# A change to a kernel

A Trainium2 kernel in Tile. Each change is traced through the code before it is run; then its result is given, and at the end why.

## The inputs

From the reference program:

~~~python
D_MODEL = 2048
BATCH = 1
SEQ = 512
DEPTH = 1
POOL_WINDOWS = (2, 4, 8, 16)
POOL_GROUPS = 4
POOL_GROUP_DIM = D_MODEL // 16
POOL_WIDTH = POOL_GROUPS * POOL_GROUP_DIM
GDN_HEAD_DIM = 128
GDN_HEADS = (3 * D_MODEL // 8) // GDN_HEAD_DIM
GDN_WIDTH = GDN_HEADS * GDN_HEAD_DIM
GDN_CONV = 4
GDN_CHUNK = 64
LRU_BLOCK_DIM = 128
LRU_WIDTH = D_MODEL - POOL_WIDTH - GDN_WIDTH
LRU_BLOCKS = LRU_WIDTH // LRU_BLOCK_DIM
LRU_CONV = 4
LRU_C = 8.0
IN_SIZES = (POOL_WIDTH, GDN_WIDTH, GDN_WIDTH, GDN_WIDTH, GDN_WIDTH, GDN_HEADS, GDN_HEADS, LRU_WIDTH, LRU_WIDTH)
IN_COLS = POOL_WIDTH + 4 * GDN_WIDTH + 2 * GDN_HEADS + 2 * LRU_WIDTH
D_FF = 3 * D_MODEL
FFN_CONV = 3
EPS = 1e-6
kernel_name = 'hymba_pool_gdn_rglru_convffn'
_drawn_inputs = setup_inputs
def setup_inputs(seed: int = 0) -> dict:
    key = jax.random.key(seed)
    ks = jax.random.split(key, 24)
    f32 = jnp.float32
    L = DEPTH
    nrm = lambda k, shape, sc: jax.random.normal(k, shape, f32) * sc
    gain = lambda k, shape: 1.0 + 0.02 * jax.random.normal(k, shape, f32)
    dt = jnp.exp(jax.random.uniform(ks[8], (L, GDN_HEADS), f32, np.log(1e-3), np.log(1e-1)))
    a0 = jax.random.uniform(ks[17], (L, LRU_WIDTH), f32, 0.9, 0.999) ** (1.0 / LRU_C)
    return {
        'x': nrm(ks[0], (BATCH, SEQ, D_MODEL), 1.0),
        'norm1_w': gain(ks[1], (L, D_MODEL)),
        'w_in': nrm(ks[2], (L, D_MODEL, IN_COLS), D_MODEL ** -0.5),
        'pool_w': nrm(ks[3], (L, POOL_GROUPS, POOL_GROUP_DIM, POOL_GROUP_DIM), POOL_GROUP_DIM ** -0.5),
        'pool_b': nrm(ks[4], (L, POOL_GROUPS, POOL_GROUP_DIM), 0.01),
        'pool_scale': 0.5 + 0.05 * jax.random.normal(ks[5], (L, POOL_WIDTH), f32),
        'gdn_conv_w': nrm(ks[6], (L, GDN_CONV, 3 * GDN_WIDTH), GDN_CONV ** -0.5),
        'gdn_a_log': jnp.log(jax.random.uniform(ks[7], (L, GDN_HEADS), f32, 1.0, 16.0)),
        'gdn_dt_bias': dt + jnp.log(-jnp.expm1(-dt)),
        'gdn_norm_w': gain(ks[9], (L, GDN_HEAD_DIM)),
        'lru_conv_w': nrm(ks[10], (L, LRU_CONV, LRU_WIDTH), LRU_CONV ** -0.5),
        'lru_conv_b': nrm(ks[11], (L, LRU_WIDTH), 0.01),
        'lru_wa': nrm(ks[12], (L, LRU_BLOCKS, LRU_BLOCK_DIM, LRU_BLOCK_DIM), LRU_BLOCK_DIM ** -0.5),
        'lru_ba': nrm(ks[13], (L, LRU_WIDTH), 0.01),
        'lru_wx': nrm(ks[14], (L, LRU_BLOCKS, LRU_BLOCK_DIM, LRU_BLOCK_DIM), LRU_BLOCK_DIM ** -0.5),
        'lru_bx': nrm(ks[15], (L, LRU_WIDTH), 0.01),
        'lru_lambda': jnp.log(a0 / (1.0 - a0)),
        'w_out': nrm(ks[16], (L, D_MODEL, D_MODEL), D_MODEL ** -0.5),
        'norm2_w': gain(ks[18], (L, D_MODEL)),
        'ffn_up': nrm(ks[19], (L, D_MODEL, 2 * D_FF), D_MODEL ** -0.5),
        'ffn_conv_w': nrm(ks[20], (L, FFN_CONV, D_FF), FFN_CONV ** -0.5),
        'ffn_down': nrm(ks[21], (L, D_FF, D_MODEL), D_FF ** -0.5),
        'final_norm_w': gain(ks[22], (D_MODEL,)),
    }
def setup_inputs(seed=0):
    import zlib
    import numpy as np
    out = dict(_drawn_inputs(seed))
    spreads = {}
    factors = {'norm1_w': 3.662,
     'pool_b': 64.0,
     'gdn_norm_w': 6.837,
     'lru_conv_b': 2.936,
     'lru_ba': 64.0,
     'lru_bx': 64.0,
     'norm2_w': 11.508,
     'final_norm_w': 7.944,
     'pool_scale': 6.437}
    for name, (base, spread) in spreads.items():
        noise = np.random.default_rng([zlib.crc32(name.encode()), seed]).standard_normal(out[name].shape)
        drawn = base * np.exp(spread * noise) if base else spread * noise
        out[name] = __import__('jax').numpy.asarray(drawn.astype(out[name].dtype))
    for name, factor in factors.items():
        out[name] = (out[name] * factor).astype(out[name].dtype)
    return out
~~~

## The kernel

This version passes the check below.

~~~python
from contextlib import ExitStack
import numpy as np
import concourse.bass as bass
import concourse.tile as tile
from concourse import mybir
F32 = mybir.dt.float32
F32R = mybir.dt.float32r
I32 = mybir.dt.int32
AF = mybir.ActivationFunctionType
ALU = mybir.AluOpType
AX = mybir.AxisListType
PSUM = bass.MemoryType.PSUM
DRAM = bass.MemoryType.DRAM
P = 128
S = 512
D = 2048
KT = D // P
NC = S // P
H = 6
NB = 6
NG = 4
WINS = (2, 4, 8, 16)
NFF = 48
EPS = 1e-6
NT = 11
NW = 4
_W = [("gcw", 72), ("lcw", 24), ("lcb", 6), ("lba", 6), ("lbx", 6), ("lam", 6), ("pb", 4), ("psc", 4),
      ("gnw", 1), ("fcw", 144), ("n1", 16), ("n2", 16), ("nf", 16)]
COL = {}
_o = 0
for _n, _w in _W:
    COL[_n] = _o
    _o += _w
NPRM = _o
U0, Q0, K0, V0, Z0, A0, XR0, GR0 = 0, 512, 1280, 2048, 2816, 3584, 3596, 4364
COL0 = {"u": U0, "q": Q0, "k": K0, "v": V0, "z": Z0, "xr": XR0, "gr": GR0}
ORDER = []
for _p in (0, 2, 4):
    ORDER += [("k", _p), ("k", _p + 1), ("q", _p), ("q", _p + 1), ("xr", _p), ("gr", _p),
              ("v", _p), ("v", _p + 1), ("xr", _p + 1), ("gr", _p + 1)]
ORDER += [("z", _h) for _h in range(H)] + [("u", _g) for _g in range(NG)]
UNITS = [(_k, _i, COL0[_k] + P * _i) for _k, _i in ORDER]
NU = len(UNITS)
KORDER = [4 + i for i in range(12)] + [0, 1, 2, 3]
G = 2
T_R, T_S, T_T, T_L = 0.216, 0.218, 0.109, 0.858
INV_WAIT = 14.0
DOWN_GAP = 1.2
ND = 4
MANUAL = {mybir.EngineType.PE}
def bc(ap, n):
    return ap.unsqueeze(2).broadcast_to([ap.shape[0], ap.shape[1], n])
class Body:
    def __init__(self, tc, io):
        self.tc, self.nc, self.io = tc, tc.nc, io
        self.now, self.cos, self.polling = 0.0, [], False
    def spawn(self, gen):
        self.cos.append([self.now, gen])
        self.poll()
    def poll(self):
        if self.polling:
            return
        self.polling = True
        for co in list(self.cos):
            if co[0] <= self.now and co in self.cos:
                try:
                    d = next(co[1])
                    co[0] = self.now + d
                except StopIteration:
                    self.cos.remove(co)
        self.polling = False
    def step(self, dt):
        self.now += dt
        self.poll()
    def ensure(self, cond):
        while not cond():
            self.now = max(self.now, min(c[0] for c in self.cos))
            self.poll()
    def mm_s(self, out, lhsT, rhs):
        self.nc.tensor.matmul(out, lhsT, rhs, start=True, stop=True)
        self.now += T_S
    def tr_s(self, out, in_):
        self.nc.tensor.transpose(out, in_, self.ident)
        self.now += T_T
    def rsqrt(self, out, a, tag, n, iters=3):
        nc = self.nc
        y = self.sm.tile([P, n], F32, tag=f"rs_y{n}", name=f"{tag}_y", bufs=3)
        t = self.sm.tile([P, n], F32, tag=f"rs_t{n}", name=f"{tag}_t", bufs=3)
        nc.vector.tensor_scalar(t.bitcast(I32), a.bitcast(I32), 1, None, op0=ALU.logical_shift_right)
        nc.vector.tensor_scalar(y.bitcast(I32), t.bitcast(I32), -1, 0x5F3759DF, op0=ALU.mult, op1=ALU.add)
        for i in range(iters):
            nc.vector.scalar_tensor_tensor(out=t, in0=y, scalar=-0.5, in1=y, op0=ALU.mult, op1=ALU.mult)
            nc.vector.tensor_tensor(out=t, in0=t, in1=a, op=ALU.mult)
            nc.vector.scalar_tensor_tensor(out=out if i == iters - 1 else y, in0=t, scalar=1.5, in1=y,
                                           op0=ALU.add, op1=ALU.mult)
    def softplus(self, pool, out, x, n, tag, sign=1.0):
        nc = self.nc
        ab = pool.tile([P, n], F32, tag=f"{tag}a", name=f"{tag}_abs")
        u = pool.tile([P, n], F32, tag=f"{tag}u", name=f"{tag}_u")
        s = pool.tile([P, n], F32, tag=f"{tag}s", name=f"{tag}_s")
        z = pool.tile([P, n], F32, tag=f"{tag}z", name=f"{tag}_z")
        nc.vector.tensor_scalar(ab, x, -1.0, None, op0=ALU.mult)
        nc.vector.tensor_tensor(out=u, in0=ab, in1=x, op=ALU.min)
        nc.scalar.activation(u, u, AF.Exp)
        nc.vector.tensor_scalar(s, u, 2.0, None, op0=ALU.add)
        nc.vector.reciprocal(s, s)
        nc.vector.tensor_tensor(out=s, in0=s, in1=u, op=ALU.mult)
        nc.vector.tensor_tensor(out=z, in0=s, in1=s, op=ALU.mult)
        nc.vector.memset(u, 1.0 / 17.0)
        for k in (15, 13, 11, 9, 7, 5, 3, 1):
            nc.vector.tensor_tensor(out=u, in0=u, in1=z, op=ALU.mult)
            nc.vector.tensor_scalar(u, u, 1.0 / k, None, op0=ALU.add)
        nc.vector.tensor_tensor(out=u, in0=u, in1=s, op=ALU.mult)
        nc.vector.tensor_scalar(ab, x, sign, 0.0, op0=ALU.mult, op1=ALU.max)
        nc.vector.scalar_tensor_tensor(out=out, in0=u, scalar=2.0, in1=ab, op0=ALU.mult, op1=ALU.add)
    def token_rstd(self, ssum, pool, tag, out):
        nc = self.nc
        n = ssum.shape[1] // P
        pt = self.aux.tile([P, S], F32, tag="aux", name=f"ps_{tag}")
        for c in range(n):
            nc.tensor.matmul(pt[:, c:c + 1], ssum[:, c * P:(c + 1) * P], self.ones[:, 0:1], start=True, stop=True)
            self.now += 0.43
        ms = pool.tile([P, n], F32, tag=f"ms{n}", name=f"ms_{tag}")
        nc.vector.tensor_scalar(ms, pt[:, 0:n], 1.0 / D, EPS, op0=ALU.mult, op1=ALU.add)
        rt = pool.tile([P, n], F32, tag=f"rt{n}", name=f"rt_{tag}")
        self.rsqrt(rt, ms, tag, n)
        yield 3.5
        ps = self.aux.tile([P, S], F32, tag="aux", name=f"{tag}_ps")
        for c in range(n):
            self.mm_s(ps[:, c * P:(c + 1) * P], rt[:, c:c + 1].broadcast_to([P, P]), self.ident)
        nc.scalar.copy(out=out, in_=ps[:, 0:n * P])
        self.rtok = rt
    def prep(self, src, name, pre="w"):
        nc = self.nc
        raw = self.wp.tile([P, 1024], F32, tag="raw", name=f"raw_{name}", bufs=3)
        nc.sync.dma_start(out=raw, in_=src)
        pool, n = (self.wp, NW) if pre == "w" else (self.wd, ND)
        hi = pool.tile([P, 1024], F32R, tag=pre + "hi", name=f"hi_{name}", bufs=n)
        lo = pool.tile([P, 1024], F32R, tag=pre + "lo", name=f"lo_{name}", bufs=n)
        nc.scalar.copy(out=hi, in_=raw)
        nc.vector.tensor_tensor(out=lo, in0=raw, in1=hi.bitcast(F32), op=ALU.subtract)
        return hi, lo
    def prep_half(self, src, i, name):
        return self.prep(src[:, 8 * i:8 * i + 8, :].rearrange("p k c -> p (k c)"), f"{name}_{i}")
    def prep_unit(self, src, name):
        return [self.prep_half(src, i, name) for i in range(2)]
    def mm3(self, ps, hi, lo, sl, a, b, start, stop):
        nc = self.nc
        nc.tensor.matmul(ps, hi[:, sl], a, start=start, stop=False)
        nc.tensor.matmul(ps, hi[:, sl], b, start=False, stop=False)
        nc.tensor.matmul(ps, lo[:, sl], a, start=False, stop=stop)
    def gemm(self, units, ah, al, before=None):
        for kt in range(KT):
            if before is not None:
                before(kt)
            sl = slice((kt % 8) * P, (kt % 8) * P + P)
            for ps, wts in units:
                hi, lo = wts[kt // 8]
                self.mm3(ps, hi, lo, sl, ah[kt], al[kt], kt == 0, kt == KT - 1)
                self.step(3 * T_R)
    def prm(self, name, i=0):
        return self.prmt[:, COL[name] + i:COL[name] + i + 1]
    def square_into(self, ssum, x, pool, d, tag, bufs, eng):
        nc = self.nc
        if d == 0:
            nc.scalar.activation(ssum, x, AF.Square)
            return
        sq = pool.tile([P, ssum.shape[1]], F32, tag=tag, name=f"sq{d}", bufs=bufs)
        nc.scalar.activation(sq, x, AF.Square)
        eng.tensor_tensor(out=ssum, in0=ssum, in1=sq, op=ALU.add)
    def split(self, x, n, name, scale=None):
        nc = self.nc
        h = self.ap_.tile([P, S], F32R, tag=f"ah{n}", name=f"{name}h{n}")
        l = self.ap_.tile([P, S], F32R, tag=f"al{n}", name=f"{name}l{n}")
        if scale is None:
            nc.scalar.copy(out=h, in_=x)
            nc.vector.tensor_tensor(out=l, in0=x, in1=h.bitcast(F32), op=ALU.subtract)
        else:
            nc.scalar.activation(h, x, AF.Copy, scale=scale)
            nc.vector.scalar_tensor_tensor(out=l, in0=x, scalar=scale, in1=h.bitcast(F32),
                                           op0=ALU.mult, op1=ALU.subtract)
        return h, l
    def run(self):
        tc, nc, io = self.tc, self.nc, self.io
        with ExitStack() as ctx:
            pool = lambda name, **k: ctx.enter_context(tc.tile_pool(name=name, **k))
            self.cp = cp = pool("const", bufs=1)
            self.sm = pool("small", bufs=1)
            self.wp = pool("wts", bufs=1)
            self.ap_ = pool("acts", bufs=1)
            self.mm = pool("mm", bufs=4, space=PSUM)
            self.aux = pool("aux", bufs=4, space=PSUM)
            self.dr = pool("scratch", bufs=1, space=DRAM)
            ctx.enter_context(tc.manual_schedule(engines=MANUAL))
            self.prmt = cp.tile([P, NPRM], F32, name="prmt")
            cst = cp.tile([P, 4, P], F32, name="cst")
            self.ident, self.upper, self.mask, self.ones = (cst[:, i, :] for i in range(4))
            self.cst = cst
            self.in_phase()
            self.out_phase()
    def psum(self, name):
        return self.mm.tile([P, S], F32, tag="mm", name=name)
    def auxt(self, name):
        return self.aux.tile([P, NC, P], F32, tag="aux", name=name)
    def tmp(self, name, shape=None):
        return self.tp.tile(shape or [P, S], F32, tag="t", name=name, bufs=NT)
    def in_phase(self):
        tc, nc, io = self.tc, self.nc, self.io
        with ExitStack() as ctx:
            pool = lambda name, **k: ctx.enter_context(tc.tile_pool(name=name, **k))
            self.yp = pool("y", bufs=1)
            g1 = self.g1 = pool("g1", bufs=1)
            self.gp = pool("gp", bufs=1)
            self.tp = pool("tp", bufs=1)
            self.hd = {h: {} for h in range(H)}
            self.pr = {p: {} for p in range(H // 2)}
            self.lh, self.y = {}, {}
            self.gates_ready = False
            ah, al = [], []
            wts = {0: [], 1: []}
            wab = g1.tile([P, KT, 12], F32, name="wab")
            wab2 = [self.wp.tile([P, 8, P], F32R, tag="whi", name=f"wab2_{i}", bufs=NW) for i in range(2)]
            ssum = g1.tile([P, S], F32, name="ssum1")
            psab = self.psum("psab")
            first = [self.psum("ps_f0"), self.psum("ps_f1")]
            for t in wab2:
                nc.gpsimd.memset(t[:, :, 24:P].bitcast(F32), 0.0)
            def x_tile(kt):
                xr = self.tmp(f"xraw{kt}")
                nc.sync.dma_start(out=xr, in_=io["xT"][:, kt, :])
                if kt == 0:
                    nc.sync.dma_start(out=self.prmt, in_=io["prm"])
                    nc.sync.dma_start(out=wab, in_=io["w_ab"])
                    for i, t in enumerate(wab2):
                        nc.scalar.copy(out=t[:, :, 0:12], in_=wab[:, 8 * i:8 * i + 8, :])
                        nc.vector.tensor_tensor(out=t[:, :, 12:24], in0=wab[:, 8 * i:8 * i + 8, :],
                                                in1=t[:, :, 0:12].bitcast(F32), op=ALU.subtract)
                h, l = self.split(xr, kt, "x", self.prm("n1", kt))
                ah.append(h)
                al.append(l)
                self.square_into(ssum, xr, self.tp, kt, "t", NT, nc.gpsimd)
            x_tile(0)
            wts[0].append(self.prep_half(io["w_in"][0], 0, "in0"))
            x_tile(1)
            wts[1].append(self.prep_half(io["w_in"][1], 0, "in1"))
            for kt in range(KT):
                if kt + 2 < KT:
                    x_tile(kt + 2)
                if kt == 4:
                    wts[0].append(self.prep_half(io["w_in"][0], 1, "in0"))
                    wts[1].append(self.prep_half(io["w_in"][1], 1, "in1"))
                if kt == 12:
                    nc.sync.dma_start(out=self.cst, in_=io["cst"])
                for t, a in enumerate((ah, al)):
                    nc.tensor.matmul(psab, wab2[kt // 8][:, kt % 8, :], a[kt], start=kt == 0 and t == 0,
                                     stop=kt == KT - 1 and t == 1)
                sl = slice((kt % 8) * P, (kt % 8) * P + P)
                for u in range(2):
                    hi, lo = wts[u][kt // 8]
                    self.mm3(first[u], hi, lo, sl, ah[kt], al[kt], kt == 0, kt == KT - 1)
                self.step(8 * T_R)
            del wts[0], wts[1]
            wts[2] = self.prep_unit(io["w_in"][2], "in2")
            wts[3] = self.prep_unit(io["w_in"][3], "in3")
            self.rstd = g1.tile([P, S], F32, name="rstd1b")
            self.rcnt = g1.tile([P, NG, 16], F32, name="rcnt")
            nc.sync.dma_start(out=self.rcnt, in_=io["rcnt"])
            self.spawn(self.gdn_gates(ssum, psab))
            self.lru_consts()
            self.start(0, first[0])
            self.start(1, first[1])
            out_w = {}
            for n in range(2, NU):
                ps = self.psum(f"ps_u{n}")
                self.gemm([(ps, wts.pop(n))], ah, al)
                if n + 2 < NU:
                    wts[n + 2] = self.prep_unit(io["w_in"][n + 2], f"in{n + 2}")
                else:
                    out_w[n + 2 - NU] = [self.prep_half(io["w_out"][n + 2 - NU], 0, f"o{n + 2 - NU}")]
                self.start(n, ps)
            for d in range(2):
                out_w[d].append(self.prep_half(io["w_out"][d], 1, f"o{d}"))
            self.ah, self.al = [], []
            def take(kt):
                for n in range(len(self.ah), min(KT, kt + 3)):
                    k = KORDER[n]
                    if n > kt and k not in self.y:
                        break
                    self.ensure(lambda: k in self.y)
                    yk = self.y[k]
                    if k >= 10:
                        yk = self.tmp(f"yr{k}")
                        nc.sync.dma_start(out=yk, in_=self.y[k])
                    h, l = self.split(yk, n, "y")
                    self.ah.append(h)
                    self.al.append(l)
            self.first_out = [self.psum(f"ps_o{d}") for d in range(2)]
            self.gemm([(self.first_out[d], out_w[d]) for d in range(2)], self.ah, self.al, before=take)
            assert not self.cos
            self.out_w = [None, None] + [self.prep_unit(io["w_out"][d], f"o{d}") for d in (2, 3)]
    def start(self, n, ps):
        kind, i, _ = UNITS[n]
        if kind in ("k", "q", "v"):
            self.spawn(self.gdn_front(kind, i, ps))
            if kind == "k" and i % 2 == 1:
                self.spawn(self.gdn_pair(i // 2))
            if kind == "v":
                self.spawn(self.gdn_scan(i))
        elif kind == "xr":
            self.spawn(self.lru_front(i, ps))
        elif kind == "gr":
            self.spawn(self.lru_gate(i, ps))
        elif kind == "z":
            self.spawn(self.z_gate(i, ps))
        else:
            self.spawn(self.pool_mixer(i, ps))
    def evac(self, ps, name):
        x1 = self.tmp(f"x1_{name}")
        self.nc.vector.tensor_tensor(out=x1, in0=ps, in1=self.rstd, op=ALU.mult)
        return x1
    def conv(self, x1, out, wname, i, K, bias=None):
        nc = self.nc
        w = lambda k: self.prm(wname, i * K + k)
        if bias is None:
            nc.scalar.activation(out, x1, AF.Copy, scale=w(K - 1))
        else:
            nc.scalar.activation(out, x1, AF.Identity, bias=bias, scale=w(K - 1))
        for d in range(1, K):
            nc.vector.scalar_tensor_tensor(out=out[:, d:], in0=x1[:, :S - d], scalar=w(K - 1 - d), in1=out[:, d:],
                                           op0=ALU.mult, op1=ALU.add)
    def gdn_gates(self, ssum, psab):
        nc, g1, io = self.nc, self.g1, self.io
        n = NC * H
        sel = g1.tile([P, 12], F32, name="sel")
        nc.sync.dma_start(out=sel, in_=io["sel"])
        hb = g1.tile([P, 2, H], F32, name="hb")
        nc.sync.dma_start(out=hb, in_=io["hb"].broadcast_to([P, 2, H]))
        abT = self.tmp("abT")
        nc.scalar.copy(out=abT, in_=psab)
        yield 1.5
        yield from self.token_rstd(ssum, g1, "n1", self.rstd)
        self.norm_ready = True
        pst = self.aux.tile([P, S], F32, tag="aux", name="ps_ab")
        for c in range(NC):
            nc.tensor.matmul(pst[:, c * 12:(c + 1) * 12], abT[:, c * P:(c + 1) * P], sel, start=True, stop=True)
            self.now += 0.43
        ab = g1.tile([P, NC, 12], F32, name="ab")
        nc.vector.tensor_tensor(out=ab, in0=pst[:, :NC * 12].rearrange("p (c h) -> p c h", c=NC),
                                in1=bc(self.rtok, 12), op=ALU.mult)
        t3 = lambda nm: g1.tile([P, NC, H], F32, name=nm)
        f2 = lambda t: t.rearrange("p c h -> p (c h)")
        beta, g, x, ea = t3("beta"), t3("g"), t3("gx"), g1.tile([P, 1, H], F32, name="ea")
        nc.vector.tensor_tensor(out=x, in0=ab[:, :, 0:H], in1=hb[:, 1:2, :].broadcast_to([P, NC, H]), op=ALU.add)
        nc.scalar.activation(beta, ab[:, :, H:2 * H], AF.Sigmoid)
        nc.scalar.activation(ea, hb[:, 0:1, :], AF.Exp)
        self.softplus(g1, f2(g), f2(x), n, "spg")
        nc.vector.scalar_tensor_tensor(out=g, in0=g, scalar=-1.0, in1=ea.broadcast_to([P, NC, H]),
                                       op0=ALU.mult, op1=ALU.mult)
        yield 9.0
        psg = self.aux.tile([P, S], F32, tag="aux", name="ps_g")
        nc.tensor.matmul(psg[:, 0:n], self.upper, f2(g), start=True, stop=True)
        nc.tensor.matmul(psg[:, n:2 * n], self.ones, f2(g), start=True, stop=True)
        self.now += 0.9
        G = g1.tile([P, 2, NC, H], F32, name="G")
        nc.vector.tensor_copy(G.rearrange("p a c h -> p (a c h)"), psg[:, 0:2 * n])
        eG = g1.tile([P, 2, NC, H], F32, name="eG")
        nc.scalar.activation(eG.rearrange("p a c h -> p (a c h)"), G.rearrange("p a c h -> p (a c h)"), AF.Exp)
        eD = t3("eD")
        nc.vector.tensor_tensor(out=eD, in0=G[:, 1], in1=G[:, 0], op=ALU.subtract)
        nc.scalar.activation(f2(eD), f2(eD), AF.Exp)
        neG = t3("neG")
        nc.vector.tensor_scalar(f2(neG), eG[:, 0].rearrange("p c h -> p (c h)"), -1.0, None, op0=ALU.mult)
        self.gg, self.G, self.eGl, self.eG, self.neG, self.eD, self.beta = g, G[:, 0], eG[:, 1], eG[:, 0], neG, eD, beta
        self.gates_ready = True
    def wait(self, cond, d=0.7):
        while not cond():
            yield d
    def gdn_front(self, kind, h, ps):
        nc, gp = self.nc, self.gp
        blk = {"q": 0, "k": 6, "v": 12}[kind] + h
        hd = self.hd[h]
        yield from self.wait(lambda: hasattr(self, "norm_ready"))
        x1 = self.evac(ps, f"{kind}{h}")
        cv = self.tmp(f"cv_{kind}{h}")
        self.conv(x1, cv, "gcw", blk, 4)
        if kind == "v":
            t = self.tmp(f"vT{h}")
        else:
            t = gp.tile([P, S], F32, tag=f"{kind}T", name=f"{kind}T{h}", bufs=3 if kind == "q" else 2)
        nc.scalar.activation(t, cv, AF.Silu)
        yield 8.0
        yield from self.wait(lambda: self.gates_ready)
        tok = self.auxt(f"tok_{kind}{h}")
        for c in range(NC):
            self.tr_s(tok[:, c, :], t[:, c * P:(c + 1) * P])
        if kind == "v":
            bv = gp.tile([P, NC, P], F32, tag="bv", name=f"bv{h}", bufs=2)
            nc.vector.tensor_tensor(out=bv, in0=tok, in1=bc(self.beta[:, :, h], P), op=ALU.mult)
            hd["bv"] = bv
            return
        sq = self.tmp(f"sq_{kind}{h}", [P, NC, P])
        ss = gp.tile([P, NC], F32, tag=f"ss_{kind}", name=f"ss_{kind}{h}", bufs=2)
        for c in range(NC):
            nc.scalar.activation(sq[:, c, :], tok[:, c, :], AF.Square, accum_out=ss[:, c:c + 1])
        nc.vector.tensor_scalar(ss, ss, EPS, None, op0=ALU.add)
        r = gp.tile([P, NC], F32, tag=f"r_{kind}", name=f"r_{kind}{h}", bufs=4)
        self.rsqrt(r, ss, f"r_{kind}{h}", NC)
        if kind == "q":
            nc.vector.tensor_scalar(r, r, float(P) ** -0.5, None, op0=ALU.mult)
            hd["rq"], hd["q"] = r, t
            yield from self.wait(lambda: "ft" in hd)
            pa = self.auxt(f"ps_at{h}")
            for c in range(NC):
                self.mm_s(pa[:, c, :], hd["k"][:, c * P:(c + 1) * P], t[:, c * P:(c + 1) * P])
            at = gp.tile([P, NC, P], F32, tag="at", name=f"at{h}", bufs=2)
            nc.vector.tensor_tensor(out=at, in0=pa, in1=hd["ft"], op=ALU.mult)
            hd["at"] = at
            return
        br = gp.tile([P, NC], F32, tag="br", name=f"br{h}", bufs=2)
        nc.vector.tensor_tensor(out=br, in0=r, in1=self.beta[:, :, h], op=ALU.mult)
        kb = self.tmp(f"kb{h}", [P, NC, P])
        nc.vector.tensor_tensor(out=kb, in0=tok, in1=bc(br, P), op=ALU.mult)
        dr = gp.tile([P, NC], F32, tag="dr", name=f"dr{h}", bufs=2)
        nc.vector.tensor_tensor(out=dr, in0=r, in1=self.eD[:, :, h], op=ALU.mult)
        kd = gp.tile([P, NC - 1, P], F32, tag="kd", name=f"kd{h}", bufs=3)
        nc.vector.tensor_tensor(out=kd, in0=tok[:, 0:NC - 1, :], in1=bc(dr[:, 0:NC - 1], P), op=ALU.mult)
        hd["kd"] = kd
        pg = self.auxt(f"ps_gb{h}")
        for c in range(NC):
            self.mm_s(pg[:, c, :], self.gg[:, c, h:h + 1].broadcast_to([P, P]), self.upper)
        ft = gp.tile([P, NC, P], F32, tag="ft", name=f"ft{h}", bufs=2)
        for c in range(NC):
            nc.vector.scalar_tensor_tensor(out=ft[:, c, :], in0=pg[:, c, :], scalar=self.G[:, c, h:h + 1],
                                           in1=self.mask, op0=ALU.subtract, op1=ALU.min)
        nc.scalar.activation(ft, ft, AF.Exp)
        nc.gpsimd.tensor_tensor(out=ft, in0=ft, in1=bc(r, P), op=ALU.mult)
        yield 7.0
        pk = self.auxt(f"ps_kb{h}")
        for c in range(NC):
            self.tr_s(pk[:, c, :], kb[:, c, :])
        kbT = gp.tile([P, NC, P], F32, tag="kbT", name=f"kbT{h}", bufs=3)
        nc.scalar.copy(out=kbT, in_=pk)
        yield 2.5
        pr = self.pr[h // 2]
        if "LT" not in pr:
            pr["LT"] = gp.tile([P, 2 * NC, P], F32, tag="LT", name=f"LT{h // 2}", bufs=1)
        pk = self.auxt(f"ps_kk{h}")
        for c in range(NC):
            self.mm_s(pk[:, c, :], t[:, c * P:(c + 1) * P], kbT[:, c, :])
        nc.vector.tensor_tensor(out=pr["LT"][:, (h % 2) * NC:(h % 2 + 1) * NC, :], in0=pk, in1=ft, op=ALU.mult)
        hd["k"], hd["kbT"], hd["ft"] = t, kbT, ft
    def gdn_pair(self, p):
        nc, gp = self.nc, self.gp
        hs = (2 * p, 2 * p + 1)
        yield from self.wait(lambda: all("ft" in self.hd[h] for h in hs))
        LT = self.pr[p]["LT"]
        d1 = self.dr.tile([4, 2 * NC, 32, 32], F32, tag="d1", name=f"d1_{p}", bufs=2)
        for b in range(4):
            nc.gpsimd.dma_start(out=d1[b].rearrange("n s c -> s n c"),
                                in_=LT[32 * b:32 * b + 32, :, 32 * b:32 * b + 32])
        ll = gp.tile([32, 32, 32], F32, tag="T", name=f"ll{p}", bufs=1)
        nc.gpsimd.dma_start(out=ll.rearrange("p s c -> p (s c)"), in_=d1.rearrange("b n s c -> (b n) (s c)"))
        tl = gp.tile([32, 32, 32], F32, tag="TT", name=f"tl{p}", bufs=1)
        nc.gpsimd.memset(tl, 0.0)
        nc.gpsimd.memset(tl.rearrange("p s c -> p (s c)")[:, 0:1024:33], 1.0)
        tm = gp.tile([32, 256], F32, tag="tm", name=f"tm{p}", bufs=1)
        for j in range(31):
            m = 31 - j
            t = tm[:, :m * (j + 1)].rearrange("p (a b) -> p a b", a=m)
            nc.gpsimd.tensor_tensor(out=t, in0=bc(ll[:, j, j + 1:32], j + 1),
                                    in1=tl[:, j:j + 1, 0:j + 1].broadcast_to([32, m, j + 1]), op=ALU.mult)
            nc.gpsimd.tensor_tensor(out=tl[:, j + 1:32, 0:j + 1], in0=tl[:, j + 1:32, 0:j + 1], in1=t,
                                    op=ALU.subtract)
            yield 1.0
        d2 = self.dr.tile([4, 2 * NC, 32, 32], F32, tag="d2", name=f"d2_{p}", bufs=2)
        nc.gpsimd.dma_start(out=d2.rearrange("b n s c -> (b n) (s c)"), in_=tl.rearrange("p s c -> p (s c)"))
        T = gp.tile([P, 2 * NC, P], F32, tag="T", name=f"T{p}", bufs=1)
        nc.gpsimd.memset(T, 0.0)
        for b in range(4):
            nc.gpsimd.dma_start(out=T[32 * b:32 * b + 32, :, 32 * b:32 * b + 32],
                                in_=d2[b].rearrange("n s c -> s n c"))
        yield INV_WAIT
        TT = gp.tile([P, 2 * NC, P], F32, tag="TT", name=f"TT{p}", bufs=1)
        nc.vector.transpose(TT.rearrange("p n c -> p (n c)"), T.rearrange("p n c -> p (n c)"))
        self.pr[p]["TT"] = TT
        for h in hs:
            s = slice((h % 2) * NC, (h % 2 + 1) * NC)
            self.spawn(self.tri_inverse(h, LT[:, s, :], T[:, s, :], TT[:, s, :]))
    def tri_inverse(self, h, LT, T, TT):
        nc = self.nc
        for lev in (32, 64):
            px = self.auxt(f"ps_x{h}_{lev}")
            for c in range(NC):
                self.mm_s(px[:, c, :], LT[:, c, :], T[:, c, :])
            X = self.tmp(f"X{h}_{lev}", [P, NC, P])
            nc.scalar.copy(out=X, in_=px)
            yield 3.0
            py = self.auxt(f"ps_yt{h}_{lev}")
            for c in range(NC):
                self.mm_s(py[:, c, :], X[:, c, :], TT[:, c, :])
            if lev == 32:
                pz = self.auxt(f"ps_y{h}_{lev}")
                for c in range(NC):
                    self.mm_s(pz[:, c, :], TT[:, c, :], X[:, c, :])
                for r in (0, 64):
                    nc.vector.tensor_scalar(TT[r:r + 32, :, r + 32:r + 64], py[r:r + 32, :, r + 32:r + 64],
                                            -1.0, None, op0=ALU.mult)
                    nc.vector.tensor_scalar(T[r + 32:r + 64, :, r:r + 32], pz[r + 32:r + 64, :, r:r + 32],
                                            -1.0, None, op0=ALU.mult)
            else:
                nc.vector.tensor_scalar(TT[0:64, :, 64:P], py[0:64, :, 64:P], -1.0, None, op0=ALU.mult)
            yield 3.0
        self.hd[h]["TT"] = TT
    def gdn_scan(self, h):
        nc, gp = self.nc, self.gp
        hd = self.hd[h]
        yield from self.wait(lambda: all(k in hd for k in ("TT", "at", "bv")))
        TT, at, kbT, bv, kd, qT = hd["TT"], hd["at"], hd["kbT"], hd["bv"], hd["kd"], hd["q"]
        o = self.tmp(f"o{h}", [P, NC, P])
        mo = gp.tile([P, NC], F32, tag="mo", name=f"mo{h}", bufs=2)
        sq = self.tmp(f"sqo{h}", [P, NC, P])
        st = None
        small = lambda tag, nm: self.tp.tile([P, P], F32, tag=tag, name=nm, bufs=3)
        for c in range(NC):
            if c == 0:
                r = bv[:, 0, :]
            else:
                a = self.auxt(f"ps_s{h}_{c}")
                self.mm_s(a[:, 0, :], kbT[:, c, :], st)
                self.mm_s(a[:, 1, :], qT[:, c * P:(c + 1) * P], st)
                r = small("r", f"r{h}_{c}")
                nc.vector.scalar_tensor_tensor(out=r, in0=a[:, 0, :], scalar=self.neG[:, c, h:h + 1], in1=bv[:, c, :],
                                               op0=ALU.mult, op1=ALU.add)
                o1 = small("o1", f"o1{h}_{c}")
                nc.scalar.activation(o1, a[:, 1, :], AF.Copy, scale=self.eG[:, c, h:h + 1])
                yield 1.6
            b = self.auxt(f"ps_v{h}_{c}")
            self.mm_s(b[:, 0, :], TT[:, c, :], r)
            vn = small("vn", f"vn{h}_{c}")
            nc.scalar.copy(out=vn, in_=b[:, 0, :])
            yield 1.6
            if c < NC - 1:
                d = self.auxt(f"ps_d{h}_{c}")
                self.mm_s(d[:, 0, :], kd[:, c, :], vn)
                st2 = small("st", f"st{h}_{c}")
                if c == 0:
                    nc.vector.tensor_copy(st2, d[:, 0, :])
                else:
                    nc.vector.scalar_tensor_tensor(out=st2, in0=st, scalar=self.eGl[:, c, h:h + 1], in1=d[:, 0, :],
                                                   op0=ALU.mult, op1=ALU.add)
                st = st2
            po = self.auxt(f"ps_o{h}_{c}")
            self.mm_s(po[:, 0, :], at[:, c, :], vn)
            if c == 0:
                nc.vector.tensor_copy(o[:, 0, :], po[:, 0, :])
            else:
                nc.vector.tensor_tensor(out=o[:, c, :], in0=po[:, 0, :], in1=o1, op=ALU.add)
            nc.scalar.activation(sq[:, c, :], o[:, c, :], AF.Square, accum_out=mo[:, c:c + 1])
            yield 1.8
        rq = hd["rq"]
        t = gp.tile([P, NC], F32, tag="mo2", name=f"mo2{h}", bufs=2)
        nc.vector.scalar_tensor_tensor(out=t, in0=rq, scalar=1.0 / P, in1=rq, op0=ALU.mult, op1=ALU.mult)
        nc.vector.tensor_tensor(out=mo, in0=mo, in1=t, op=ALU.mult)
        nc.vector.tensor_scalar(mo, mo, EPS, None, op0=ALU.add)
        fac = gp.tile([P, NC], F32, tag="fac", name=f"fac{h}", bufs=2)
        self.rsqrt(fac, mo, f"ro{h}", NC)
        nc.vector.tensor_tensor(out=fac, in0=fac, in1=rq, op=ALU.mult)
        nc.gpsimd.tensor_tensor(out=o, in0=o, in1=bc(fac, P), op=ALU.mult)
        yield 7.0
        pt = self.auxt(f"ps_ot{h}")
        for c in range(NC):
            self.tr_s(pt[:, c, :], o[:, c, :])
        yt = self.yp.tile([P, S], F32, name=f"y_gdn{h}")
        nc.scalar.activation(yt, pt.rearrange("p c d -> p (c d)"), AF.Copy, scale=self.prm("gnw"))
        hd["o"] = yt
    def z_gate(self, h, ps):
        nc, hd = self.nc, self.hd[h]
        x1 = self.evac(ps, f"z{h}")
        sz = self.tmp(f"sz{h}")
        nc.scalar.activation(sz, x1, AF.Silu)
        yield from self.wait(lambda: "o" in hd)
        nc.vector.tensor_tensor(out=hd["o"], in0=hd["o"], in1=sz, op=ALU.mult)
        self.y[4 + h] = hd["o"]
    def lru_consts(self):
        nc, g1 = self.nc, self.g1
        n = NB
        sp = g1.tile([P, n], F32, name="lsp")
        self.softplus(g1, sp, self.prmt[:, COL["lam"]:COL["lam"] + n], n, "spl", sign=-1.0)
        self.sc, self.nsc = g1.tile([P, n], F32, name="lsc"), g1.tile([P, n], F32, name="lnsc")
        nc.vector.tensor_scalar(self.sc, sp, -8.0, None, op0=ALU.mult)
        nc.vector.tensor_scalar(self.nsc, sp, 8.0, None, op0=ALU.mult)
    def lru_front(self, b, ps):
        nc, io = self.nc, self.io
        wl = self.gp.tile([P, 2, P], F32, tag="wl", name=f"wl{b}", bufs=2)
        nc.sync.dma_start(out=wl, in_=io["w_lru"][:, :, b, :])
        x1 = self.evac(ps, f"xr{b}")
        xc = self.tmp(f"xc{b}")
        self.conv(x1, xc, "lcw", b, 4, bias=self.prm("lcb", b))
        yield 8.0
        gates = []
        for gi, bn in enumerate(("lba", "lbx")):
            pg = self.aux.tile([P, S], F32, tag="aux", name=f"ps_l{b}_{gi}")
            nc.tensor.matmul(pg, wl[:, gi, :], xc, start=True, stop=True)
            self.now += T_L
            t = self.tmp(f"lg{b}_{gi}")
            nc.scalar.activation(t, pg, AF.Sigmoid, bias=self.prm(bn, b))
            gates.append(t)
        r, i = gates
        nc.gpsimd.tensor_tensor(out=i, in0=i, in1=xc, op=ALU.mult)
        a = self.tmp(f"la{b}")
        nc.scalar.activation(a, r, AF.Exp, scale=self.sc[:, b:b + 1])
        nc.scalar.activation(r, r, AF.Tanh, scale=self.nsc[:, b:b + 1])
        a2 = self.tmp(f"la2{b}")
        nc.gpsimd.tensor_tensor(out=a2, in0=a, in1=a, op=ALU.mult)
        nc.vector.scalar_tensor_tensor(out=a2, in0=a2, scalar=1.0, in1=r, op0=ALU.add, op1=ALU.mult)
        nc.scalar.activation(a2, a2, AF.Sqrt)
        nc.vector.memset(a2[:, 0:1], 1.0)
        nc.vector.tensor_tensor(out=i, in0=i, in1=a2, op=ALU.mult)
        hh = self.tmp(f"lh{b}")
        nc.vector.tensor_tensor_scan(out=hh, data0=a, data1=i, initial=0.0, op0=ALU.mult, op1=ALU.add)
        self.lh[b] = hh
    def lru_gate(self, b, ps):
        nc = self.nc
        x1 = self.evac(ps, f"gr{b}")
        nc.scalar.activation(x1, x1, AF.Gelu_apprx_tanh)
        yield from self.wait(lambda: b in self.lh)
        yl = self.tmp(f"yl{b}")
        nc.vector.tensor_tensor(out=yl, in0=self.lh[b], in1=x1, op=ALU.mult)
        y = self.dr.tile([P, S], F32, name=f"y_lru{b}")
        nc.gpsimd.dma_start(out=y, in_=yl)
        self.y[10 + b] = y
    def pool_mixer(self, g, ps):
        nc = self.nc
        win = WINS[g]
        wp = self.gp.tile([P, P], F32, tag="wl", name=f"wp{g}", bufs=2)
        nc.sync.dma_start(out=wp, in_=self.io["w_pool"][:, g, :])
        u = self.evac(ps, f"u{g}")
        s, k = u, 1
        while k < win:
            s2 = self.tmp(f"pl{g}_{k}")
            nc.scalar.copy(out=s2[:, :k], in_=s[:, :k])
            nc.vector.tensor_tensor(out=s2[:, k:], in0=s[:, k:], in1=s[:, :S - k], op=ALU.add)
            s, k = s2, 2 * k
        d = self.tmp(f"pd{g}")
        nc.vector.scalar_tensor_tensor(out=d, in0=s, scalar=1.0 / win, in1=u, op0=ALU.mult, op1=ALU.subtract)
        nc.vector.tensor_tensor(out=d[:, :win], in0=s[:, :win], in1=self.rcnt[:, g, :win], op=ALU.mult)
        nc.vector.tensor_tensor(out=d[:, :win], in0=d[:, :win], in1=u[:, :win], op=ALU.subtract)
        yield 6.0
        pp = self.aux.tile([P, S], F32, tag="aux", name=f"ps_p{g}")
        nc.tensor.matmul(pp, wp, d, start=True, stop=True)
        self.now += T_L
        y = self.tmp(f"y_pool{g}")
        nc.vector.tensor_scalar(y, pp, self.prm("pb", g), self.prm("psc", g), op0=ALU.add, op1=ALU.mult)
        self.y[g] = y
    def out_phase(self):
        tc, nc, io = self.tc, self.nc, self.io
        with ExitStack() as ctx:
            pool = lambda name, **k: ctx.enter_context(tc.tile_pool(name=name, **k))
            xp = pool("xacc", bufs=1)
            g2 = pool("g2", bufs=1)
            fp = pool("ffn", bufs=1)
            self.wd = pool("wdown", bufs=1)
            acc = []
            for d in range(KT):
                t = xp.tile([P, S], F32, name=f"acc{d}")
                nc.sync.dma_start(out=t, in_=io["xT"][:, d, :])
                acc.append(t)
            ssum = g2.tile([P, S], F32, tag="ssum", name="ssum2")
            rstd = g2.tile([P, S], F32, tag="rstd", name="rstd2")
            ah, al = [], []
            def out_done(d, ps):
                nc.vector.tensor_tensor(out=acc[d], in0=acc[d], in1=ps, op=ALU.add)
                self.square_into(ssum, acc[d], fp, d, "v1", 2, nc.gpsimd)
            def take(kt):
                while len(ah) < min(KT, kt + 3):
                    d = len(ah)
                    h, l = self.split(acc[d], d, "m", self.prm("n2", d))
                    ah.append(h)
                    al.append(l)
            out_done(0, self.first_out[0])
            out_done(1, self.first_out[1])
            wts = self.out_w
            up = {}
            for d in range(2, KT):
                ps = self.psum(f"ps_o{d}")
                self.gemm([(ps, wts[d])], self.ah, self.al)
                if d + 2 < KT:
                    wts.append(self.prep_unit(io["w_out"][d + 2], f"o{d + 2}"))
                else:
                    up[d + 2 - KT] = self.prep_unit(io["w_up"][0, d + 2 - KT], f"up{d + 2 - KT}")
                out_done(d, ps)
            gh, gl = {}, {}
            def up_weights(n):
                if n < 2 * NFF:
                    up[n] = self.prep_unit(io["w_up"][n // 2, n % 2], f"up{n}")
            def down_weights(j0, i):
                return [self.prep(io["w_down"][j][:, 1024 * i:1024 * i + 1024], f"d{j}_{i}", "d")
                        for j in range(j0, j0 + G)]
            def down_tile(j0, wd, d, sl):
                ps = self.aux.tile([P, S], F32, tag="aux", name=f"ps_d{j0}_{d}")
                n = sl.stop - sl.start
                wsl = slice((d % 8) * P, (d % 8) * P + P)
                for i in range(G):
                    hi, lo = wd[i]
                    self.mm3(ps[:, :n], hi, lo, wsl, gh[j0 + i][:, sl], gl[j0 + i][:, sl], i == 0, i == G - 1)
                self.now += 3 * G * T_R * n / S
                nc.vector.tensor_tensor(out=acc[d][:, sl], in0=acc[d][:, sl], in1=ps[:, :n], op=ALU.add)
            def down(j0):
                yield 6.0
                for d in range(KT):
                    if d % 8 == 0:
                        wd = down_weights(j0, d // 8)
                        yield 2.0
                    down_tile(j0, wd, d, slice(0, S))
                    yield DOWN_GAP
            def glu(j, pg):
                x1 = fp.tile([P, S], F32, tag="x1", name=f"fx{j}", bufs=2)
                nc.vector.tensor_tensor(out=x1, in0=pg, in1=rstd, op=ALU.mult)
                cv = fp.tile([P, S], F32, tag="cv", name=f"fc{j}", bufs=1)
                self.conv(x1, cv, "fcw", j, 3)
                nc.scalar.activation(cv, cv, AF.Gelu_apprx_tanh)
                return cv
            def glu2(j, cv, pv):
                v1 = fp.tile([P, S], F32, tag="v1", name=f"fv{j}", bufs=2)
                nc.vector.tensor_tensor(out=v1, in0=pv, in1=rstd, op=ALU.mult)
                nc.vector.tensor_tensor(out=v1, in0=v1, in1=cv, op=ALU.mult)
                gh[j] = fp.tile([P, S], F32R, tag="gh", name=f"gh{j}", bufs=4)
                gl[j] = fp.tile([P, S], F32R, tag="gl", name=f"gl{j}", bufs=4)
                nc.scalar.copy(out=gh[j], in_=v1)
                nc.vector.tensor_tensor(out=gl[j], in0=v1, in1=gh[j].bitcast(F32), op=ALU.subtract)
            for j in range(NFF):
                if j == 0:
                    pg, pv = self.psum("ps_g0"), self.psum("ps_v0")
                    take(1)
                    self.gemm([(pg, up.pop(0)), (pv, up.pop(1))], ah, al, before=take)
                    up_weights(2)
                    up_weights(3)
                    for _ in self.token_rstd(ssum, g2, "n2", rstd):
                        pass
                    cv = glu(j, pg)
                else:
                    pg = self.psum(f"ps_g{j}")
                    self.gemm([(pg, up.pop(2 * j))], ah, al)
                    up_weights(2 * j + 2)
                    cv = glu(j, pg)
                    pv = self.psum(f"ps_v{j}")
                    self.gemm([(pv, up.pop(2 * j + 1))], ah, al)
                    up_weights(2 * j + 3)
                glu2(j, cv, pv)
                if j % G == G - 1 and j < NFF - 1:
                    self.ensure(lambda: not self.cos)
                    self.spawn(down(j - G + 1))
            self.ensure(lambda: not self.cos)
            j0 = NFF - G
            wl = [down_weights(j0, i) for i in range(2)]
            HS = S // 2
            s3 = g2.tile([P, 2, HS], F32, tag="ssum", name="ssum3")
            r3 = g2.tile([P, 2, HS], F32, tag="rstd", name="rstd3")
            def finish(t):
                sl = slice(t * HS, (t + 1) * HS)
                yield 3.0
                yield from self.token_rstd(s3[:, t, :], g2, f"n3_{t}", r3[:, t, :])
                for d in range(0, KT, 2):
                    o = fp.tile([P, 2, HS], F32, tag="x1", name=f"out{d}_{t}", bufs=2)
                    for e in range(2):
                        nc.vector.scalar_tensor_tensor(out=o[:, e, :], in0=acc[d + e][:, sl],
                                                       scalar=self.prm("nf", d + e), in1=r3[:, t, :],
                                                       op0=ALU.mult, op1=ALU.mult)
                    nc.sync.dma_start(out=io["outT"][:, d:d + 2, sl], in_=o)
                    yield 1.0
            for t in range(2):
                sl = slice(t * HS, (t + 1) * HS)
                for d in range(KT):
                    down_tile(j0, wl[d // 8], d, sl)
                    self.square_into(s3[:, t, :], acc[d][:, sl], fp, d, "v1", 2, nc.gpsimd)
                    self.step(0.0)
                self.spawn(finish(t))
            self.ensure(lambda: not self.cos)
def _layout(inputs):
    c = np.ascontiguousarray
    a = {k: np.asarray(v) for k, v in inputs.items()}
    ch = lambda v: v.reshape(-1, P).T
    r = {}
    x = a["x"][0]
    r["x"] = c(x)
    r["xT"] = c(x.reshape(S, KT, P).transpose(2, 1, 0))
    w = a["w_in"][0].reshape(KT, P, -1)
    r["w_in"] = c(np.stack([w[:, :, c0:c0 + P].transpose(1, 0, 2) for _, _, c0 in UNITS]))
    r["w_ab"] = c(w[:, :, A0:A0 + 12].transpose(1, 0, 2))
    wo = a["w_out"][0].reshape(KT, P, KT, P)[np.array(KORDER)]
    r["w_out"] = c(wo.transpose(2, 1, 0, 3))
    r["w_up"] = c(a["ffn_up"][0].reshape(KT, P, 2, NFF, P).transpose(3, 2, 1, 0, 4))
    r["w_down"] = c(a["ffn_down"][0].reshape(NFF, P, D))
    r["w_lru"] = c(np.stack([a["lru_wa"][0], a["lru_wx"][0]]).transpose(2, 0, 1, 3))
    r["w_pool"] = c(a["pool_w"][0].transpose(1, 0, 2))
    taps = lambda v: v.reshape(v.shape[0], -1, P).transpose(2, 1, 0).reshape(P, -1)
    cols = {"gcw": taps(a["gdn_conv_w"][0]), "lcw": taps(a["lru_conv_w"][0]), "lcb": ch(a["lru_conv_b"][0]),
            "lba": ch(a["lru_ba"][0]), "lbx": ch(a["lru_bx"][0]), "lam": ch(a["lru_lambda"][0]),
            "pb": ch(a["pool_b"][0]), "psc": ch(a["pool_scale"][0]), "gnw": ch(a["gdn_norm_w"][0]),
            "fcw": taps(a["ffn_conv_w"][0]), "n1": ch(a["norm1_w"][0]), "n2": ch(a["norm2_w"][0]),
            "nf": ch(a["final_norm_w"])}
    r["prm"] = c(np.concatenate([cols[n] for n, _ in _W], axis=1))
    r["hb"] = c(np.stack([a["gdn_a_log"][0], a["gdn_dt_bias"][0]])[None])
    i = np.arange(P)
    up = i[None, :] >= i[:, None]
    r["cst"] = c(np.stack([np.eye(P), up, np.where(up, 0.0, -1e30), np.ones((P, P))]).astype(np.float32)
                 .transpose(1, 0, 2))
    sel = np.zeros((P, 12), np.float32)
    sel[:12] = sel[12:24] = np.eye(12)
    r["sel"] = sel
    cnt = np.stack([np.minimum(np.arange(16) + 1, n) for n in WINS]).astype(np.float32)
    r["rcnt"] = c(np.broadcast_to((np.float32(1) / cnt)[None], (P, NG, 16)))
    return r
def kernel(**inputs):
    import concourse.bacc as bacc
    from concourse.bass_utils import run_bass_kernel_spmd
    nc = bacc.Bacc("TRN2", target_bir_lowering=False, num_devices=1)
    arrays, io = {}, {}
    for name, v in _layout(inputs).items():
        arrays[f"in_{name}"] = v
        io[name] = nc.dram_tensor(f"in_{name}", v.shape, mybir.dt.from_np(v.dtype), kind="ExternalInput").ap()
    io["outT"] = nc.dram_tensor("outT", (P, KT, S), F32, kind="ExternalOutput").ap()
    with tile.TileContext(nc) as tc:
        Body(tc, io).run()
    r = run_bass_kernel_spmd(nc, [arrays], core_ids=[0])
    o = np.asarray(r.results[0]["outT"])
    return np.ascontiguousarray(o.transpose(2, 1, 0)).reshape(1, S, D)
~~~

## The check

Each version is built for the chip and then run in the instruction-level simulator with its race detector on. The run must end, and the outputs must be finite and agree with the reference within bounds. A version can fail by a data race, a semaphore race, a deadlock, NaN or inf, wrong values, a read of memory that it has not written, or a refusal by the build. The simulator fills memory that was never written with NaN and refuses most reads of bytes that still belong to an earlier tile. Tile gives a tile its slot at its first write; tiles of one tag take their slots in the order in which the code first writes them, while other ready work may be reordered; a deadlock over slots is found when the kernel is built.

## Change 1, to the kernel above

~~~diff
--- before.py
+++ after.py
@@ -47,7 +47,7 @@
 INV_WAIT = 14.0
 DOWN_GAP = 1.2
 ND = 4
-MANUAL = {mybir.EngineType.PE}
+MANUAL = {mybir.EngineType.PE, mybir.EngineType.DVE, mybir.EngineType.Activation, mybir.EngineType.Pool, mybir.EngineType.SP}
 def bc(ap, n):
     return ap.unsqueeze(2).broadcast_to([ap.shape[0], ap.shape[1], n])
 class Body:
@@ -219,7 +219,7 @@
             ah, al = [], []
             wts = {0: [], 1: []}
             wab = g1.tile([P, KT, 12], F32, name="wab")
-            wab2 = [self.wp.tile([P, 8, P], F32R, tag="whi", name=f"wab2_{i}", bufs=NW) for i in range(2)]
+            wab2 = [self.gp.tile([P, 8, P], F32R, tag=("LT", "T")[i], name=f"wab2_{i}", bufs=1) for i in range(2)]
             ssum = g1.tile([P, S], F32, name="ssum1")
             psab = self.psum("psab")
             first = [self.psum("ps_f0"), self.psum("ps_f1")]
~~~

### Trace

1. Hunk 1 widens `MANUAL` from PE to PE, DVE, Activation, Pool and SP, so `tc.manual_schedule(engines=MANUAL)` fixes code order on all five queues. It touches every pool tag and no shapes. Hunk 2 moves `wab2_0` and `wab2_1` from tag `whi` (bufs=NW=4, pool `wts`) to tags `LT` and `T` of `self.gp` (bufs=1).

2. Hunk 2, names and space. `self.gp = pool("gp", bufs=1)` is executed before the list, so the name exists. `[P, 8, P]` at 4 bytes is 4096 B per partition; `LT` and `T{p}` are `[P, 2 * NC, P]` = 4096 B, and `ll` is 32·32·4 = 4096 B. No slot grows, and `whi` keeps 4.

3. Hunk 2, contents. `nc.gpsimd.memset(t[:, :, 24:P].bitcast(F32), 0.0)` writes columns 24–127, and `x_tile(0)` writes 0:12 and 12:24 before kt=0's matmul. All 128 columns are written. The operands stay in SBUF and the engines are unchanged.

4. Can the next owners collide? `wab2_0` is read for kt 0–7 and `wab2_1` for kt 8–15. The next `LT` write is `pr["LT"]` in `gdn_front("k", 0)`, after `gates_ready`; the next `T` tile is `ll0`, later still. All psab matmuls precede both in code.

5. Hunk 1 turns slots into a question of code order: a first write that needs a slot whose old tile still has a reader later in the code now blocks its whole queue. Test `whi` at startup: `in0_0`, `in1_0`, then at kt==4 `in0_1`, `in1_1`: four tiles, four slots. With wab2 left in `whi`, the ACT copy at kt==4 would have waited for the kt=7 matmul, which needs `x_tile(7)` behind it on ACT. Hunk 2 removes that cycle.

6. Later weights: `wts.pop(n)` in `gemm` precedes `prep_unit` of n+2, so units n+1 and n+2 fill four slots at n=2, n=20 and n=37. At n=38 and 39 one w_out half follows each gemm, then the other halves after the loop: four again. `raw` (3) is read inside its own `prep`. `dhi` has ND=4; `down_weights` gives two per half, and a final `ensure` precedes the four of `wl`.

7. PSUM: `mm` has 4. psab, f0, f1 and u2 fill it, and `abT` reads psab at the spawn, before u2. The fronts evacuate f0 and f1 once norm_ready, about 7 µs into u2's 10.4 µs. Every `aux` tile is evacuated within its own coroutine step; the most at once is py plus pz.

8. Single-slot gdn tags. The modelled clock: startup ends near 27.6, pair 0 starts near 60, its 31 steps (each about 1.3 by poll granularity) and INV_WAIT end near 114, the inverses near 128, the scans near 165. Unit 10 (`k2`) ends near 150–160, so `LT1` is written near 170 and `tl1` later: after the last reads of LT0 and TT0. `qT3` (3 slots) needs q0 after unit 13, also later. `kd`, `kbT`, `at` and `bv` fit likewise. These clock values are estimates.

9. Scan tags of 3: at a new `st2`, one scan holds the old and the new state and the other scan one: 3. `r`, `o1` and `vn` hold at most one per scan.

10. Tag `t`, 11 slots. Two scans hold `o` and `sqo`: 4. An lru step adds at most r, i, a, a2: 4. A waiting kb or front's x1, cv run in separate steps and add about 2. That is about 10 or fewer. At the end, pool outputs hold up to 4 and a `pool_mixer` step 3–4. `take` adds one `yr` at a time.

11. Out phase: at `glu2(j0+3)` four `gh` tiles are live, and `self.ensure(lambda: not self.cos)` finishes `down(j0)` before `gh` j0+4. `cv` (1) is read by `glu2` before the next `glu`. `ssum3` and `rstd3` follow the last reads of `ssum2` and `rstd2`. `ah{n}` is rewritten only after the preceding gemms.

12. Could fixed order drop a semaphore or race? The order constrains issue only; Tile still tracks the accesses and emits the waits. Pool's DMA round trips through d1 and d2 wait on earlier code only. The Trainium skill says a Pool instruction that reads partitions a different Q7 core wrote in the preceding Pool instruction needs a wait; Tile supplies the waits between dependent Pool instructions.

13. Weighing: no slot is found whose earlier tile is read later in code than the next first write, so every wait points backwards. The riskiest new access is `ll0` or `LT0` over wab2, closed by the psab matmuls all lying before `self.spawn(self.gdn_gates(ssum, psab))`. The remaining risk is the estimated count on tag `t`, which would show as a deadlock. Forecast: it passes.

Verdict before the run: it passes the check (chance of passing: 83 in 100).

### Result

The version passed the check.

## Why change 1 passed

A near version deadlocked:

~~~text
DeadlockException: Deadlock detected!
Tile hi_in0_1_213 (needed by I-215, InstTensorCopy from kernel.py::140) is waiting for a slot of tag 'whi' of pool 'wts' (bufs=4); all of that tag's slots are held by hi_in0_0_115, hi_in1_0_130, wab2_0_92, wab2_1_93.
If the tiles on a line above must be live at the same time, raise bufs= for their tag or give some of them another tag.
  line 823, in kernel: with tile.TileContext(nc) as tc:
~~~

From that version to this one:

~~~diff
--- before.py
+++ after.py
@@ -220,5 +220,5 @@
             wts = {0: [], 1: []}
             wab = g1.tile([P, KT, 12], F32, name="wab")
-            wab2 = [self.wp.tile([P, 8, P], F32R, tag="whi", name=f"wab2_{i}", bufs=NW) for i in range(2)]
+            wab2 = [self.gp.tile([P, 8, P], F32R, tag=("LT", "T")[i], name=f"wab2_{i}", bufs=1) for i in range(2)]
             ssum = g1.tile([P, S], F32, name="ssum1")
             psab = self.psum("psab")
~~~

With every queue in `MANUAL`, a first write that lacks a free slot stops everything behind it on its engine. The place that matters here is startup: at kt==4, `x_tile(6)` has been issued, then `prep_half(io["w_in"][0], 1, "in0")` copies into `hi_in0_1`, and only at kt==5 does `x_tile(7)` follow.

The near version kept `wab2` in tag `whi`. Its message says `hi_in0_1_213` waits while `hi_in0_0_115`, `hi_in1_0_130`, `wab2_0_92` and `wab2_1_93` hold all four slots. By the code, the first halves and `wab2_0` are last read at kt=7 and `wab2_1` at kt=15. The kt=7 matmuls need `ah[7]`, whose ACT work sits behind the blocked copy. The message names the slots, not this link through `x_tile(7)`, so that part is likely.

Here `tag=("LT", "T")[i]` leaves `whi` exactly `in0_0`, `in1_0`, `in0_1`, `in1_1`. The borrowed slots return in time: `LT0` and `ll0` are written by code emitted after all psab matmuls. Before the change only PE was fixed, so ACT's `x_tile(7)` work could be scheduled ahead of the copy.

The rule, a fixed queue blocked by a slot whose release lies behind it, comes from the code and the message. Nothing here was run on a chip.

The trace in hindsight. The forecast was right. Step 5 decided it: it named the `whi` cycle through `x_tile(7)` and counted four tiles for four slots; the near version's message bears out the full `whi` slots, not the link through `x_tile(7)`, which rests on the code. Step 4 closed the borrowed `LT` and `T` slots.

Step 10 is an incomplete count: "about 10 or fewer" leaves out tiles held across yields, such as `X{h}_{lev}` in `tri_inverse`, `sz` in `z_gate`, `xc`, `vT` and a waiting `self.lh[b]`. Step 8's times were estimates by its own words, and "`kd`, `kbT`, `at` and `bv` fit likewise" was not traced. The pass settles that neither of these tag groups deadlocks.

To carry over. When all queues are put in code order, check each tag at each first write that lacks a free slot: the old tile's last reader or writer must not depend on work issued later on the queue that the write would block.
